# A change to a kernel

A Trainium2 kernel in raw Bass for eight cores. Each change is traced through the code before it is run; then its result is given, and at the end why.

## The inputs

From the reference program:

~~~python
D_MODEL = 1024
BATCH = 2
SEQ = 16384
DEPTH = 4
DEC_BATCH = 8
DEC_SEQ = 32
PAST_LEN = 4096
CHUNK = 64
D_MIX = D_MODEL
D_A = D_MIX // 2
N_A_HEADS = 4
A_HEAD_DIM = D_A // N_A_HEADS
GMLP_CHUNK = 128
D_B = D_MIX // 4
POOL_WINDOWS = (2, 4, 8, 16)
N_POOL_GROUPS = len(POOL_WINDOWS)
POOL_GROUP = D_B // N_POOL_GROUPS
POOL_HIST = max(POOL_WINDOWS) - 1
D_C = D_MIX - D_A - D_B
CONV_W = 3
CONV_HIST = CONV_W - 1
D_IN = 2 * D_A + D_B + 3 * D_C
D_FF = 11 * D_MODEL // 4
EPS = 1e-6
kernel_name = 'hybrid_stream_gmlp_pool_shortconv'
def setup_inputs(seed: int = 0) -> dict:
    key = jax.random.key(seed)
    ks = jax.random.split(key, 24)
    f32 = jnp.float32
    nrm = lambda k, s, sc: jax.random.normal(k, s, f32) * sc
    return {
        'x_prompt': nrm(ks[0], (BATCH, SEQ, D_MODEL), 1.0),
        'x_sample': nrm(ks[1], (DEC_BATCH, DEC_SEQ, D_MODEL), 1.0),
        'state_pool': nrm(ks[2], (DEPTH, DEC_BATCH, POOL_HIST, D_B), 1.0),
        'state_conv': nrm(ks[3], (DEPTH, DEC_BATCH, CONV_HIST, D_C), 1.0),
        'state_ffn_conv': nrm(ks[4], (DEPTH, DEC_BATCH, CONV_HIST, 2 * D_FF), 1.0),
        'norm1_g': 1.0 + nrm(ks[5], (DEPTH, D_MODEL), 0.02),
        'w_in': nrm(ks[6], (DEPTH, D_MODEL, D_IN), D_MODEL ** -0.5),
        'w_s': nrm(ks[7], (DEPTH, N_A_HEADS, GMLP_CHUNK, GMLP_CHUNK), 0.5 * GMLP_CHUNK ** -0.5),
        'b_s': 1.0 + nrm(ks[8], (DEPTH, N_A_HEADS, GMLP_CHUNK), 0.1),
        'w_pool': nrm(ks[9], (DEPTH, N_POOL_GROUPS, POOL_GROUP, POOL_GROUP), POOL_GROUP ** -0.5),
        'pool_scale': 1.0 + nrm(ks[10], (DEPTH, D_B), 0.1),
        'w_conv': nrm(ks[11], (DEPTH, CONV_W, D_C), CONV_W ** -0.5),
        'w_out': nrm(ks[12], (DEPTH, D_MIX, D_MODEL), D_MIX ** -0.5),
        'norm2_g': 1.0 + nrm(ks[13], (DEPTH, D_MODEL), 0.02),
        'w_up': nrm(ks[14], (DEPTH, D_MODEL, 2 * D_FF), D_MODEL ** -0.5),
        'w_fconv': nrm(ks[15], (DEPTH, CONV_W, 2 * D_FF), CONV_W ** -0.5),
        'b_fconv': nrm(ks[16], (DEPTH, 2 * D_FF), 0.02),
        'w_down': nrm(ks[17], (DEPTH, D_FF, D_MODEL), D_FF ** -0.5),
        'final_g': 1.0 + nrm(ks[18], (D_MODEL,), 0.02),
    }
~~~

## The kernel

This version passes the check below. Parts that the changes do not touch are left out, as marked.

~~~python
import numpy as np
import concourse.bass as bass
import concourse.mybir as mybir
from contextlib import ExitStack
from concourse.bass_utils import run_bass_kernel_spmd
F32 = mybir.dt.float32
BF16 = mybir.dt.bfloat16
F16 = mybir.dt.float16
ALU = mybir.AluOpType
AF = mybir.ActivationFunctionType
D = 1024
KC = 8
DEPTH = 4
DFF = 2816
NJ = 22
NCH = 44
# ... lines 17 to 20 left out
HALO = 384
GAP = 2
PX = 14
# ... lines 24 to 26 left out
NSLOT = 8
SLOT = KC * 256
# ... lines 29 to 45 left out
NCST = O_M01 + 2
class Tile:
    def __init__(self, idx, tok0, T, cut, last, out=None):
# ... lines 49 to 62 left out
        self.first = idx == 0
# ... lines 64 to 70 left out
    def n1(self, l):
        if self.first and l == 0:
# ... lines 73 to 85 left out
NBACK = 2
LEAD = NJ - NBACK
NSH = 5
DN_ORDER = [(m, gi) for gi in range(2) for m in range(2)] + [(m, gi) for m in range(2, NSH) for gi in range(2)] + \
    [(m, gi) for gi in range(2) for m in range(NSH, KC)]
OUT_KS = [0, 1, 2, 3, 6, 7, 4, 5]
# ... lines 92 to 98 stand in the diff
def seven(n):
    return n >= DEPTH and n % DEPTH < DEPTH - 1
def npos(n):
    return P_DN + (len(DN_SEVEN) if seven(n) else 2 * KC)
FIRST = [0]
for _n in range(5 * DEPTH):
# ... lines 105 to 111 stand in the diff
    mid = t.D[l] + half
    todo = [(j, [(a0, a1)], 0) for j in range(NFRONT)] + [(j, [(b0, b1)], 1) for j in range(NFRONT)]
    todo += [(j, [(a0, mid), (mid, b1)], 1) for j in range(NFRONT, LEAD)]
    todo += [(j, [(a0, a1)], 0) for j in range(LEAD, NJ)] + [(j, [(b0, b1)], 1) for j in range(LEAD, NJ)]
    out, at, had = [], 0, {}
    for p, (j, cols, ui) in enumerate(todo):
# ... lines 118 to 122 left out
        before = [had[s] for s in spots if s in had]
# ... lines 124 to 130 left out
        self.at = at
# ... lines 132 to 134 left out
class Line:
    def __init__(self, eng):
        self.eng = eng
        self.past = {}
        self.dma_start = eng.dma_start
    def wait_ge(self, sem, value):
        if self.past.get(sem.name, 0) < value:
            self.past[sem.name] = value
            self.eng.wait_ge(sem, value)
PE_SEMS = ["pin", "pv", "pu", "pmix", "pgate", "ppool", "pout", "pn", "pup", "pdn"]
ACT_SEMS = ["hist", "keep", "acc", "p", "seed", "vt", "vf", "u", "qc", "saved", "yp", "sq", "ln", "rs", "ev", "ups", "silu",
# ... lines 146 to 152 stand in the diff
    for _ in range(2):
        nc, counts = program(counts)
    return nc
def program(known):
    nc = bass.Bass("TRN2", target_bir_lowering=False)
    tiles = TILES
    TMAX = max(t.T for t in tiles)
# ... lines 160 to 162 left out
    def din(name, shape):
        return nc.dram_tensor(name, list(shape), F32, kind="ExternalInput").ap()
    def dout(name, shape):
        return nc.dram_tensor(name, list(shape), F32, kind="ExternalOutput").ap()
    xT = din("xT", [128, KC, NTOK + GAP + SAMP])
    cst_d = din("cst", [128, NCST])
# ... lines 169 to 181 left out
    w_dn_d = din("w_dn_r", [DEPTH, KC, 2, 128, BLK])
    seven_d = nc.dram_tensor("w_seven", [DEPTH - 1, KC // 2, 128, 7 * BLK], F16, kind="Internal").ap()
# ... lines 184 to 191 left out
    cst = sb("cst_t", [128, NCST], F32)
# ... lines 193 to 197 left out
    ring = sb("ring", [128, NSLOT, SLOT], BF16)
    xbuf = [sb("m_x0", [128, KC, TMAX], F32), sb("m_x1", [128, KC, T1], F32)]
# ... lines 200 to 208 left out
    fix = sb("fix", [128, DEPTH * NCH, 2], F32)
# ... lines 210 to 243 left out
    s_hid = cv.skip([128, NJ, TW], F16)
    s_f = [[cv.skip([128, 2, FW], F32) for _ in range(NF)] for _ in range(2)]
    s_end = cv.skip([128, 3, 448], F16)
    ub = (cv.top + 63) // 64 * 64
    cv.t = sb("union", [128, ub // 4], F32)
    u_b, vt, P, A1, A2, acc, Q, d_b = [cv.view(s) for s in (s_u, s_vt, s_P, s_A1, s_A2, s_acc, s_Q, s_d)]
    hid_t = cv.view(s_hid)
    first_sq = cv.view((s_hid[0], [128, KC, 512], BF16))
    end_t = cv.view(s_end)
# ... lines 253 to 259 stand in the diff
    nq = [cv.t[:, nqo + i * SQW:nqo + (i + 1) * SQW] for i in range(6)]
    ycf = ycat_t[:].rearrange("p a b -> p (a b)").bitcast(F32)
    yq = [ycf[:, i * SQW:(i + 1) * SQW] for i in range(7)]
    xflat = xbuf[1][:].rearrange("p a b -> p (a b)")
    ioff = [0]
    def ix(n, dt=F32):
# ... lines 266 to 281 left out
    ps = nc.alloc_psum_tensor("ps", [128, 8, 512], F32)
    def C(off, n=1):
        return cst[:, off:off + n]
    S = {}
    value = {}
    steps = {}
    def up(name, *step):
        value[name] = value.get(name, 0) + 1
        steps[(name,) + step] = value[name]
        return S[name], 1
    def up16(name, *step):
        value[name] = value.get(name, 0) + 16
        steps[(name,) + step] = value[name]
        return S[name], 16
    def at(name, *step):
        return S[name], known[(name,) + step] if known else 1
    def slot(n, pos):
        i = FIRST[n] + pos
        return ("fast%d" if seven(n) and pos >= P_DN else "ring%d") % (i % NSLOT), i
    def wview(n, pos):
        return (ring16 if pos >= P_DN else ring)[:, (FIRST[n] + pos) % NSLOT, :]
    def freed_by(n, pos):
        if pos < P_V:
            return "pin", n, 1, pos, 1
        if pos < P_U:
            return "pv", n, tiles[n // DEPTH].chunks(n % DEPTH)[-1][0] // 128
        if pos < P_GB:
            return "pu", n, 2 * (pos - P_U) + 1, 1
        if pos < P_OUT:
            return "pgate", n, 1, 1
        if pos < P_UP:
            return "pout", n, 1, 2 * (pos - P_OUT) + 1
        if pos < P_DN:
            pl = plan_of(tiles[n // DEPTH], n % DEPTH)
            return "pup", n, max(p for p, it in enumerate(pl) if it[0] == pos - P_UP), 1
        if seven(n):
            return ("pdn", n) + DN_SEVEN[pos - P_DN]
        return "pdn", n, 1, (pos - P_DN) // 2
    def w_source(n, pos):
# ... lines 321 to 329 left out
        if pos < P_DN:
            return w_up_d[l, pos - P_UP]
        if seven(n):
            c, q = DN_SEVEN[pos - P_DN]
            return seven_d[l, q][:, LEFT[c] * BLK:(LEFT[c] + 1) * BLK]
        return w_dn_d[l, (pos - P_DN) // 2, (pos - P_DN) % 2]
    def w_place(n, pos):
        return wview(n, pos)[:, 0:BLK] if pos >= P_DN else wview(n, pos)
    def sums(t, i):
        w = (t.T - t.D[0]) // 2
        if i < NPAIR - 1:
# ... lines 341 to 390 left out
    def dn_norm(n, gi):
        return ("n1", n + 1, gi) if n % DEPTH < DEPTH - 1 else ("nf", n // DEPTH, gi)
# ... lines 393 to 396 left out
    for t in tiles[:-1]:
        held[t.idx] = [("st%d" % (2 * t.idx % 4 + gi), 2 * t.idx + gi + 1) for gi in range(2)]
    def tensor_program(eng):
# ... lines 400 to 427 left out
        def h1_half(t, l, n, i, k):
            if t.first and l == 0 or i < 2:
                pe.wait_ge(*at("h", "n1", n, i, k))
        def mixer(t, l, n):
            T = t.T
            halves = t.halves(l)
            def project(gi, s_, j, steps_):
# ... lines 435 to 439 left out
                pe.wait_ge(*at(*slot(n, P_IN + s_)))
# ... lines 441 to 447 left out
            def v_chunk(t0, L):
# ... lines 449 to 451 left out
                for half in range(2):
                    pe.wait_ge(*at(*slot(n, P_V + half)))
                if t.first and l == 0:
# ... lines 455 to 481 left out
            for m in range(4):
                wv = wview(n, P_U + m // 2).rearrange("p (t k m) -> p t k m", t=2, k=KC)
                for gi, (c0, c1) in enumerate(halves):
                    b = take("u", n, m, gi)
                    bank_of["pu", n, m, gi] = b
                    pe.wait_ge(*at(*slot(n, P_U + m // 2)))
# ... lines 488 to 491 left out
            for gi, (q0, q1) in enumerate(halves):
                pieces = [(cs, max(cs, q0), min(cs + 128, q1)) for cs in range(q0 // 128 * 128, q1, 128)]
                banks = [take("ya", n, gi, hd) for hd in range(4)]
                pe.wait_ge(*at("prep", "bias"))
                o_ = l * BSW
                for hd in range(4):
# ... lines 498 to 500 left out
                    while i < len(pieces):
# ... lines 502 to 506 left out
                        elif a > cs or e_ < cs + 128:
# ... lines 508 to 522 left out
                pe.wait_ge(*at("prep", "mask"))
                for cs, a, e_ in pieces:
                    pe.wait_ge(*at("vt", n, cs // 128))
                for hd in range(4):
                    b = banks[hd]
                    for pi, (cs, a, e_) in enumerate(pieces):
# ... lines 529 to 537 left out
                for j in range(2):
                    b = take("yg", n, gi, j)
                    bank_of["pgate", n, gi, j] = b
                    pe.wait_ge(*at(*slot(n, P_GB)))
# ... lines 542 to 544 left out
                for j in range(2):
                    b = take("yp", n, gi, j)
                    bank_of["ppool", n, gi, j] = b
                    pe.wait_ge(*at("wp"))
# ... lines 549 to 553 left out
                for m in range(KC):
# ... lines 555 to 557 left out
                    pe.wait_ge(*at(*slot(n, P_OUT + m // 2)))
                    for i, k in enumerate(OUT_KS):
# ... lines 560 to 567 left out
        def ffn(t, l, n):
            lag = up_lag(t, l)
            done = 0
            for p, (j, cols, ui, fi, fh, _) in enumerate(plan_of(t, l)):
# ... lines 572 to 574 left out
                for t_ in range(2):
# ... lines 576 to 578 left out
                    for i, (a, e_) in enumerate(cols):
# ... lines 580 to 582 left out
                        pe.wait_ge(*at(*slot(n, P_UP + j)))
                        if a == 0:
                            if not t.first:
# ... lines 586 to 597 left out
            for p, (j, cols, ui, fi, fh, _) in enumerate(plan_of(t, l)):
# ... lines 599 to 605 left out
        def down(t, l, n, last_hid):
            opened = {}
            def part(m, gi, ka, kb):
# ... lines 609 to 613 left out
                for k in range(ka, kb):
                    wv = wview(n, P_DN + 2 * m + k % 2)
                    pe.wait_ge(*at(*slot(n, P_DN + 2 * m + k % 2)))
# ... lines 617 to 621 left out
            for g, (m, gi) in enumerate(DN_ORDER):
                if (m, gi) == (NSH + 1, 1):
                    ones(dn_norm(n, 0))
# ... lines 625 to 627 left out
                part(m, gi, LEAD if m < 2 else 0, NJ)
                if l == DEPTH - 1 and not t.last and g in (0, 2):
                    ones(("n1", n + 1, g // 2))
        def down_seven(t, l, n, last_hid):
            w = (t.T - t.D[l]) // 2
            where = {}
# ... lines 634 to 640 stand in the diff
                pe.wait_ge(*at(*slot(n, P_DN + DN_SEVEN.index((c, q)))))
                wv = wview(n, P_DN + DN_SEVEN.index((c, q)))
                if c == 2:
                    pe.wait_ge(*at("p1", n, q))
                if c == 3:
                    pe.wait_ge(*at("xpart" if q < 2 else "xd", n, q, 22))
                if c == 4:
                    pe.wait_ge(*at("xd" if q < 2 else "xpart", n, q, 22))
                for i in range(ia, ib):
                    if c == 1:
                        pe.wait_ge(*at("hid", n, last_hid[2 * i, 0]))
                    elif c == 2:
                        pe.wait_ge(*at("hid", n, last_hid[2 * i + 1, 0]))
                    elif c == 3:
                        pe.wait_ge(*at("hid", n, last_hid[2 * i + 1, 1]))
                    elif c == 5:
                        pe.wait_ge(*at("mixv" if i == NPAIR - 1 else "mixp", n, i, 1))
                    elif c == 6:
                        pe.wait_ge(*at("mixv", n, i, 2))
                    elif c == 7:
                        pe.wait_ge(*at("mixv" if i == NPAIR - 1 else "mixp", n, i, 3))
                    else:
                        pe.wait_ge(*at("mixv", n, i, 4))
                    if (c, q, i) == (5, 3, 5):
                        ones(dn_norm(n, 0))
                    mm = eng.matmul(ps[:, b, 0:w], wv[:, i * 128:(i + 1) * 128], right(t, c, i), start=c in (1, 5, 6, 7) and i == 0,
                                    stop=i == NPAIR - 1,
                                    skip_group_check=c in (2, 3, 4))
                if ib == NPAIR:
# ... lines 670 to 678 stand in the diff
            org[0] = t.base
            for l in range(DEPTH):
                mixer(t, l, t.idx * DEPTH + l)
                ffn(t, l, t.idx * DEPTH + l)
        ones(("nf", len(tiles) - 1, 1))
    def scalar_program(eng):
# ... lines 685 to 687 left out
        def square(nid, k, m=None):
            x = xbuf[tile_of(nid).idx % 2]
# ... lines 690 to 704 left out
            emptied[place] = ("add",) + nid + (k,) if k < KC - 2 else sum_step(nid)
            eng.activation(out=scratch(nid, si), in_=x[:, m, a:e_], func=AF.Square).then_inc(*up("sq", *nid, k))
        def root(nid):
            a, e_ = span(nid)
            act.wait_ge(*at("cst"))
# ... lines 710 to 714 left out
        def direct(nid, buf, off, step):
            x = xbuf[0]
            a, e_ = span(nid)
            for k in range(0, KC, step):
                if k == 0:
                    act.wait_ge(*at(*{0: ("xa",), 2: ("xc",), 1: ("xe",)}[nid[2]]))
                if k == 4 and nid[2] == 0:
                    act.wait_ge(*at("xb"))
                sq = eng.activation(out=buf[:, k, off:off + e_ - a], in_=x[:, k, a:e_], func=AF.Square)
            sq.then_inc(*up("dsa", *nid))
        def mixer(t, l, n):
# ... lines 726 to 728 left out
            if n:
                act.wait_ge(*at("pdn", n - 1, *((3, 3) if seven(n - 1) else (1, KC - 1))))
                if not t.first:
# ... lines 732 to 735 left out
            if not t.first:
                act.wait_ge(*at("keep", n - DEPTH))
# ... lines 738 to 743 left out
            def take_p(gi, j):
# ... lines 745 to 748 left out
                ins = eng.activation(out=P[:, j, 16 + c0:16 + e_], in_=ps[:, b, 0:e_ - c0], func=AF.Copy)
                if e_ < c1:
                    ins = eng.activation(out=P[:, j, 16 + PX + e_:16 + PX + c1], in_=ps[:, b, e_ - c0:c1 - c0], func=AF.Copy)
                ins.then_inc(*up("p", n, gi, j))
            def take_v(t0, L):
# ... lines 754 to 757 left out
                if t.last and L < 128:
                    if l:
                        act.wait_ge(*at("vst", l - 1))
# ... lines 761 to 811 left out
            for m in range(4):
                for gi, (c0, c1) in enumerate(halves):
# ... lines 814 to 816 left out
            for gi, (q0, q1) in enumerate(halves):
# ... lines 818 to 826 left out
        def ffn(t, l, n):
# ... lines 828 to 840 left out
            for p, (j, cols, ui, fi, fh, before) in enumerate(plan):
                np_, w = len(cols), cols[0][1] - cols[0][0]
                if p == 2 * NFRONT and not t.last:
                    act.wait_ge(*at("h", "n2", n, 1, KC - 1))
                    eng.activation(out=hhist[:, l, :, :], in_=h[:, :, T:T + 2], func=AF.Copy).then_inc(*up("keep", n))
# ... lines 846 to 871 left out
            for g, (m, gi) in enumerate(DN_ORDER):
                if (m, gi) == (NSH + 1, 1):
                    root(dn_norm(n, 0))
# ... lines 875 to 877 left out
                square(dn_norm(n, gi), m)
        def down_seven(t, l, n):
            w = (t.T - t.D[l]) // 2
            def first(q):
# ... lines 882 to 884 left out
            def summed(gi, k):
                m = SUM_ORDER[gi][k]
                act.wait_ge(*at("xd", n, m // 2, 10 * (m % 2 + 1) + gi + 1))
                square(dn_norm(n, gi), k, m)
            for q in range(2):
                first(q)
            for gi, k in ((0, 0), (1, 0), (0, 1), (1, 1), (1, 2), (0, 2), (1, 3), (0, 3)):
                summed(gi, k)
            for q in range(2, 4):
                act.wait_ge(*at("u2", n, q - 2))
                first(q)
# ... lines 896 to 898 left out
            root(dn_norm(n, 0))
            for k in range(5, KC):
                summed(1, k)
        eng.dma_start(out=xbuf[0][:, 4:8, 96:tiles[0].cin[0]], in_=xT[:, 4:8, 96:tiles[0].cin[0]]).then_inc(*up16("xb"))
# ... lines 903 to 910 left out
    def vector_program(eng):
        dve = Line(eng)
        def scale(nid, ka, kb):
            a, e_ = span(nid)
            t = tile_of(nid)
            x = xbuf[t.idx % 2]
            dve.wait_ge(*at("rs", *nid))
            for k in range(ka, kb):
                if nid == ("n1", 0, 1) and k == 0:
                    dve.wait_ge(*at("xe",))
                if nid == ("n1", 0, 2) and k == 0:
                    dve.wait_ge(*at("xc"))
# ... lines 923 to 932 left out
        def finish_sum(nid):
# ... lines 934 to 936 left out
            eng.tensor_tensor(out=pair, in0=pair, in1=last, op=ALU.add).then_inc(*up("pp", *nid))
            dve.wait_ge(*at("add", *nid, KC - 3))
            dve.wait_ge(*at("pp", *nid))
            eng.tensor_tensor(out=accb[:, acc_at[nid], 0:n], in0=total(nid), in1=pair, op=ALU.add).then_inc(*up("sumv", *nid))
        def masks():
# ... lines 942 to 947 left out
            eng.tensor_tensor(out=wsC[:], in0=wsCf[0:LC], in1=maskC[0:LC].rearrange("p (a b) -> p a b", a=1).broadcast_to([LC, nm, LC]),
                              op=ALU.mult).then_inc(*up("prep", "mask"))
            dve.wait_ge(*at("ie"))
            eng.tensor_copy(out=bsh, in_=bsf).then_inc(*up("prep", "b0"))
            dve.wait_ge(*at("prep", "b0"))
            eng.tensor_tensor(out=bsr, in0=bsf, in1=bsh, op=ALU.subtract).then_inc(*up("prep", "b1"))
            dve.wait_ge(*at("prep", "b1"))
            eng.tensor_scalar(out=bsf, in0=bsh, scalar1=C(O_M01), scalar2=None, op0=ALU.mult).then_inc(*up("prep", "b2"))
            dve.wait_ge(*at("prep", "b2"))
            eng.scalar_tensor_tensor(out=bs2[:], in0=bsr, scalar=C(O_M01 + 1), in1=bsf, op0=ALU.mult,
                                     op1=ALU.add).then_inc(*up("prep", "bias"))
        def sample_rows():
            wf = cst[:, O_WF:O_WF + DEPTH * NCH * 3].rearrange("p (c t) -> p c t", t=3)
            nn = DEPTH * NCH
            dve.wait_ge(*at("if"))
            eng.tensor_tensor(out=fix[:], in0=sffn, in1=wf[:, :, 0:1].broadcast_to([128, nn, 2]), op=ALU.mult).then_inc(*up("prep", "f0"))
            eng.tensor_tensor(out=ftmp, in0=sffn[:, :, 1:2], in1=wf[:, :, 1:2], op=ALU.mult).then_inc(*up("prep", "f1"))
            dve.wait_ge(*at("prep", "f1"))
            eng.tensor_tensor(out=fix[:, :, 0:1], in0=fix[:, :, 0:1], in1=ftmp, op=ALU.add).then_inc(*up("prep", "fix"))
        def mixer(t, l, n):
# ... lines 968 to 970 left out
            x = xbuf[t.idx % 2]
            def product(gi, j):
                c0, c1 = (Q0, t.cin[l]) if gi == 0 else (t.cin[l], T)
                dve.wait_ge(*at("acc", n, gi, j))
                dve.wait_ge(*at("pin", n, gi, 1, j))
                eng.tensor_tensor(out=Q[:, j, 2 + c0:2 + c1], in0=ps[:, bank_of["pin", n, gi, 1, j], 0:c1 - c0], in1=acc[:, j, c0:c1],
                                  op=ALU.mult).then_inc(*up("q", n, gi, j))
            lag = in_lag(t, l)
            for g in range(6):
                if g == lag:
                    for nid in late_norm(n):
                        scale(nid, 0, KC)
                if g in (2, 3):
                    product(0, g - 2)
            if n == 0:
                scale(("n1", 0, 2), 0, KC)
                scale(("n1", 0, 1), 0, KC)
                masks()
            if n == 1:
                sample_rows()
            for j in range(2):
                product(1, j)
            for j in range(2):
                wc = O_WCV + (l * 2 + j) * 3
                dve.wait_ge(*at("qc", n, j))
                if t.last:
                    dve.wait_ge(*at("seed", n, 1))
                eng.scalar_tensor_tensor(out=acc[:, j, M:T], in0=Q[:, j, 1 + M:1 + T], scalar=C(wc + 1), in1=acc[:, j, M:T], op0=ALU.mult,
                                         op1=ALU.add).then_inc(*up("conv", n, j, 0))
                dve.wait_ge(*at("conv", n, j, 0))
                eng.scalar_tensor_tensor(out=acc[:, j, M:T], in0=Q[:, j, M:T], scalar=C(wc), in1=acc[:, j, M:T], op0=ALU.mult,
                                         op1=ALU.add).then_inc(*up("conv", n, j, 1))
            dve.wait_ge(*at("saved", n, 0))
            dve.wait_ge(*at("conv", n, 1, 1))
            for j in range(2):
                for half in range(2):
# ... lines 1007 to 1009 left out
                    for (a, e_, o) in ([(M, s0, 0), (s0, T, PX)] if t.last else [(M, T, 0)]):
                        ins = eng.scalar_tensor_tensor(out=d_b[p0:p1, j, a:e_], in0=src[p0:p1, j, 16 + o + a:16 + o + e_],
                                                       scalar=cst[p0:p1, O_INVW + j:O_INVW + j + 1],
                                                       in1=P[p0:p1, j, 16 + o + a:16 + o + e_], op0=ALU.mult, op1=ALU.subtract)
                    if t.first:
                        a0 = 16 + HALO
                        ins.then_inc(*up("dif", n, j, half, 0))
                        dve.wait_ge(*at("dif", n, j, half, 0))
                        dve.wait_ge(*at("pool", n, 3))
                        eng.tensor_tensor(out=src[p0:p1, j, a0:a0 + 16], in0=src[p0:p1, j, a0:a0 + 16],
                                          in1=cst[p0:p1, O_INVC + 16 * j:O_INVC + 16 * j + 16],
                                          op=ALU.mult).then_inc(*up("dif", n, j, half, 1))
                        dve.wait_ge(*at("dif", n, j, half, 1))
                        ins = eng.tensor_tensor(out=d_b[p0:p1, j, HALO:HALO + 16], in0=src[p0:p1, j, a0:a0 + 16],
                                                in1=P[p0:p1, j, a0:a0 + 16], op=ALU.subtract)
                    ins.then_inc(*up("dif", n, j, half))
            for gi, (q0, q1) in enumerate(halves):
# ... lines 1027 to 1031 left out
                for j in range(2):
                    if t.last:
                        dve.wait_ge(*at("vst", l))
# ... lines 1035 to 1038 left out
                for m in range(KC):
# ... lines 1040 to 1043 left out
                    eng.tensor_tensor(out=x[:, m, q0:q1], in0=ps[:, bank_of["pout", n, gi, m], 0:q1 - q0], in1=x[:, m, q0:q1],
                                      op=ALU.add).then_inc(*up("xo", n, gi, m))
                finish_sum(("n2", n, gi))
        def ffn(t, l, n):
            x = xbuf[t.idx % 2]
            plan = plan_of(t, l)
            lag = up_lag(t, l)
            for p, (j, cols, ui, fi, fh, _) in enumerate(plan):
# ... lines 1052 to 1054 left out
                for t_ in range(2):
                    b, c = bank_of["pup", n, p, t_], t_ * NJ + j
                    wo = O_WF + (l * NCH + c) * 3
                    buf = fscr[t_][fi][:, fh:fh + np_, 0:w]
                    dve.wait_ge(*at("ev", n, p, t_))
                    eng.scalar_tensor_tensor(out=buf, in0=ps[:, b:b + np_, 1:w + 1], scalar=C(wo + 1), in1=buf, op0=ALU.mult,
                                             op1=ALU.add).then_inc(*up("tap", n, p, t_, 1))
# ... lines 1062 to 1070 stand in the diff
                        for i_ in range(i):
                            mix(t, n, i_)
                    mix(t, n, i)
            if seven(n):
# ... lines 1075 to 1080 stand in the diff
                    scale(dn_norm(n, 0), 0, KC)
# ... lines 1082 to 1087 stand in the diff
                    finish_sum(dn_norm(n, gi))
                    if gi == 0 and t.first and l < DEPTH - 1 and t.V[l + 1] < HALO:
                        a0 = t.V[l + 1]
                        eng.tensor_scalar(out=x[:, :, a0:HALO], in0=x[:, :, a0:HALO], scalar1=C(O_FLAG), scalar2=None,
                                          op0=ALU.mult).then_inc(*up("flag", n))
                        dve.wait_ge(*at("flag", n))
        def mix(t, n, i):
# ... lines 1095 to 1097 left out
            eng.tensor_tensor(out=t2, in0=b22, in1=t1, op=ALU.subtract).then_inc(*up("mixv", n, i, 2))
            dve.wait_ge(*at("mixv", n, i, 2))
            eng.tensor_tensor(out=t4, in0=b21, in1=t2, op=ALU.subtract).then_inc(*up("mixv", n, i, 4))
        def mix_all(t, n, i, p):
# ... lines 1102 to 1104 left out
            eng.tensor_tensor(out=t3, in0=b22, in1=t1, op=ALU.subtract).then_inc(*up("mixv", n, i, 3))
            dve.wait_ge(*at("mixv", n, i, 3))
            eng.tensor_tensor(out=t1, in0=t1, in1=b11, op=ALU.subtract).then_inc(*up("mixv", n, i, 1))
            dve.wait_ge(*at("mixv", n, i, 1))
            eng.tensor_tensor(out=t2, in0=b22, in1=t1, op=ALU.subtract).then_inc(*up("mixv", n, i, 2))
            dve.wait_ge(*at("mixv", n, i, 2))
            eng.tensor_tensor(out=t4, in0=b21, in1=t2, op=ALU.subtract).then_inc(*up("mixv", n, i, 4))
        def down_seven(t, l, n, x):
            w = (t.T - t.D[l]) // 2
            def grow(q, part, c, name="xd"):
# ... lines 1115 to 1121 left out
                eng.tensor_tensor(out=x[:, m, c0:c1], in0=ps[:, bank_of["pdn", n, c, q], 0:w], in1=x[:, m, c0:c1],
                                  op=ALU.add).then_inc(*up(name, n, q, part))
            def second(q):
# ... lines 1125 to 1128 left out
                eng.tensor_tensor(out=fscr[0][1][:, q % 2, 0:w], in0=ps[:, bank_of["pdn", n, 6, q], 0:w], in1=fscr[0][0][:, q % 2, 0:w],
                                  op=ALU.add).then_inc(*up("u2", n, q))
# ... lines 1131 to 1145 left out
            for q in range(2, 4):
                grow(q, 21, 4)
            finish_sum(dn_norm(n, 0))
            for q in range(2, 4):
                grow(q, 22, 5)
            scale(dn_norm(n, 0), 0, KC)
# ... lines 1152 to 1165 stand in the diff
        eng.memset(ones_b[:], 1.0).then_inc(*up("init", "ones"))
        nid = ("n1", 0, 0)
        a, e_ = span(nid)
        for k in range(1, KC, 2):
            dve.wait_ge(*at("xa" if k < 4 else "xb"))
            ins = eng.tensor_tensor(out=first_sq[:, k, 0:e_ - a], in0=xbuf[0][:, k, a:e_], in1=xbuf[0][:, k, a:e_], op=ALU.mult)
        ins.then_inc(*up("dsv", *nid))
        dve.wait_ge(*at("cst"))
# ... lines 1174 to 1180 left out
    def gpsimd_program(eng):
        pool = Line(eng)
        def load(i):
            if i >= len(WHERE):
                return
            n, pos = WHERE[i]
# ... lines 1187 to 1193 stand in the diff
        def add(nid, k):
            s = total(nid)
            if 1 <= k < KC - 2:
                pool.wait_ge(*at("sq", *nid, k))
                if k > 1:
                    pool.wait_ge(*at("add", *nid, k - 1))
                eng.tensor_tensor(out=s, in0=s, in1=scratch(nid, square_at[nid, k]), op=ALU.add).then_inc(*up("add", *nid, k))
        def mixer(t, l, n):
            F = t.F[l]
            W = 16 + t.T + t.px
            for s_ in range(3):
                refill(n, P_IN + s_)
# ... lines 1206 to 1209 left out
            eng.tensor_tensor(out=A1[:, :, F + 1:W], in0=P[:, :, F + 1:W], in1=P[:, :, F:W - 1], op=ALU.add).then_inc(*up("pool", n, 0))
            pool.wait_ge(*at("pool", n, 0))
            eng.tensor_tensor(out=A2[:, :, F + 3:W], in0=A1[:, :, F + 3:W], in1=A1[:, :, F + 1:W - 2], op=ALU.add).then_inc(*up("pool", n, 1))
            pool.wait_ge(*at("pool", n, 1))
            eng.tensor_tensor(out=A1[:, 1, F + 7:W], in0=A2[:, 1, F + 7:W], in1=A2[:, 1, F + 3:W - 4], op=ALU.add).then_inc(*up("pool", n, 2))
            pool.wait_ge(*at("pool", n, 2))
            eng.tensor_tensor(out=A2[:, 1, F + 15:W], in0=A1[:, 1, F + 15:W], in1=A1[:, 1, F + 7:W - 8], op=ALU.add).then_inc(*up("pool", n, 3))
            for pos in range(P_V, P_GB):
                refill(n, pos)
            for gi in range(2):
                if gi == 1:
                    refill(n, P_GB)
                for m in range(KC):
                    add(("n2", n, gi), m)
                    if gi == 1 and m % 2 == 1:
                        refill(n, P_OUT + m // 2)
        def ffn(t, l, n):
# ... lines 1227 to 1239 left out
            def mix(i):
                b11, b12, b21, b22 = parts(t, i)
                t2, t3, t4 = sums(t, i)
                if i == 0 and l == 0:
                    for st in held[t.idx - 1]:
                        pool.wait_ge(*at(*st))
                for p_ in range(len(plan)):
                    if plan[p_][0] in (2 * i, 2 * i + 1):
                        pool.wait_ge(*at("hid", n, p_))
                eng.tensor_tensor(out=t3, in0=b22, in1=b12, op=ALU.subtract).then_inc(*up("mixp", n, i, 3))
                pool.wait_ge(*at("mixp", n, i, 3))
# ... lines 1251 to 1259 stand in the diff
                        if p == 2 * NFRONT:
                            for i in range(NFRONT // 2):
                                mix(i)
                        elif p > 2 * NFRONT and plan[p - 1][0] % 2 and len(plan[p - 1][1]) == 2:
                            mix(plan[p - 1][0] // 2)
                if np_ == 2 and crossing:
                    nid, k = crossing.pop(0)
                    add(nid, k)
                    if k == KC - 1:
# ... lines 1269 to 1271 left out
                        eng.tensor_tensor(out=pair, in0=pair, in1=end, op=ALU.add).then_inc(*up("add", *nid, KC - 2))
                        pool.wait_ge(*at("add", *nid, KC - 2))
                        eng.tensor_tensor(out=accb[:, acc_at[nid], 0:w1], in0=total(nid), in1=pair, op=ALU.add).then_inc(*up("sump", *nid))
                if last and ui == 1:
                    a0 = t.T - SAMP - cols[-1][0]
                    for t_ in range(2):
                        buf = fscr[t_][fi][:, fh + np_ - 1, a0:a0 + 2]
                        pool.wait_ge(*at("prep", "fix"))
                        pool.wait_ge(*at("tap", n, p, t_))
                        eng.tensor_tensor(out=buf, in0=buf, in1=fix[:, l * NCH + t_ * NJ + j, :], op=ALU.add).then_inc(*up("fixed", n, p, t_))
                if ui == 1:
                    refill(n, P_UP + j)
            gate(len(plan) - 1)
            if seven(n):
                x = xbuf[t.idx % 2]
                def spread(q, part):
# ... lines 1288 to 1292 left out
                    eng.tensor_tensor(out=x[:, m, c0:c1], in0=x[:, m, c0:c1], in1=fscr[0][1][:, q % 2, 0:c1 - c0],
                                      op=ALU.add).then_inc(*up("xu", n, q, part))
                for q0 in (0, 2):
                    for q, part in ((q0, 22), (q0 + 1, 22), (q0, 12), (q0, 21), (q0 + 1, 12), (q0 + 1, 21)):
                        spread(q, part)
                    if q0 == 0:
                        for pos in range(12):
# ... lines 1300 to 1308 stand in the diff
                if gi == 1:
# ... lines 1310 to 1323 stand in the diff
        eng.dma_start(out=wpool[:], in_=wpool_d).then_inc(*up16("wp"))
        for i in range(5, NSLOT):
            load(i)
        for t in tiles:
            org[0] = t.base
            for l in range(DEPTH):
                mixer(t, l, t.idx * DEPTH + l)
                ffn(t, l, t.idx * DEPTH + l)
    def sync_program(eng):
        sp = Line(eng)
        def store(dst, src):
            i = nst[0] % 4
            nst[0] += 1
            eng.dma_start(out=dst, in_=src).then_inc(*up16("st%d" % i, nst[0]))
            return "st%d" % i, nst[0]
        def load_x(t):
            x = xbuf[t.idx % 2]
            for i, (c0, c1) in enumerate([(0, t.cin[0]), (t.cin[0], t.T)]):
                for st in held.get(t.idx - 2, []):
                    sp.wait_ge(*at(*st))
# ... lines 1344 to 1349 stand in the diff
            a, e_ = max(c0, HALO if t.first else 0), min(c1, t.nreal)
            o0 = t.tok0 + a - HALO
            step = 2 if t.last and gi == 1 else KC
            for k in range(0, KC, step):
                sp.wait_ge(*at("fin", "nf", t.idx, gi, k + step - 1))
                store(yT_d[:, k:k + step, o0:o0 + e_ - a], x[:, k:k + step, a:e_])
# ... lines 1356 to 1358 left out
        eng.dma_start(out=xbuf[0][:, 0:4, 96:ca], in_=xT[:, 0:4, 96:ca]).then_inc(*up16("xa"))
        eng.dma_start(out=cst[:], in_=cst_d).then_inc(*up16("cst"))
        eng.dma_start(out=xbuf[0][:, :, 0:96], in_=xT[:, :, 0:96]).then_inc(*up16("xc"))
        eng.dma_start(out=xbuf[0][:, :, ca:tiles[0].T], in_=xT[:, :, ca:tiles[0].T]).then_inc(*up16("xe",))
        for pos in (3, 4):
            sp.wait_ge(*at(*slot(0, pos)))
        for i_, (dst, src) in zip("abcdefgh", [
                (wsTf, wsT_d), (maskt, mask_d), (wsCf[0:LC], wsC_d), (maskC[0:LC], maskC_d), (bsf, bs2_d), (sffn, sffn_d),
                (pso[:, :, 1, :, :], spool_d), (qso[:, :, 1, :, :], sconv_d)]):
            eng.dma_start(out=dst, in_=src).then_inc(*up16("i" + i_))
        for t in tiles:
            for l in range(DEPTH):
                n = t.idx * DEPTH + l
                if l == 0 and t.idx:
# ... lines 1373 to 1391 stand in the diff
            save_y(t, 0)
        nlast = NLAY - 1
        sp.wait_ge(*at("saved", nlast, 1))
        eng.dma_start(out=o_pool, in_=pso[:]).then_inc(*up16("misc", 0))
        eng.dma_start(out=o_conv, in_=qso[:]).then_inc(*up16("misc", 1))
        sp.wait_ge(*at("ups", nlast, NCH - 1))
        eng.dma_start(out=o_ffn, in_=upst[:]).then_inc(*up16("misc", 2))
        save_y(tiles[-1], 1)
        for i in range(4):
            sp.wait_ge(S["st%d" % i], value["st%d" % i])
        sp.wait_ge(*at("misc", 2))
        sp.wait_ge(*at("vst", DEPTH - 1))
    turn = 0
    for n in range(NLAY):
# ... lines 1406 to 1409 left out
        seq += [dn_norm(n, 0), dn_norm(n, 1)]
# ... lines 1411 to 1413 left out
    with ExitStack() as es:
        for n_ in PE_SEMS + ACT_SEMS + DVE_SEMS + POOL_SEMS + DMA_SEMS:
            S[n_] = es.enter_context(nc.semaphore(n_))
# ... lines 1417 to 1438 left out
def prep_shared(inp):
# ... lines 1440 to 1454 left out
    sh["w_dn_r"] = np.ascontiguousarray(wd).reshape(DEPTH, KC, 2, 128, BLK)
# ... lines 1456 to 1478 left out
    wp = f("w_pool")
    wpb = np.zeros((128, DEPTH, 2, 128), np.float32)
    for j in range(2):
        for half in range(2):
            wpb[half * 64:(half + 1) * 64, :, j, half * 64:(half + 1) * 64] = wp[:, 2 * j + half].transpose(1, 0, 2)
# ... lines 1484 to 1509 left out
def run(inp):
# ... lines 1511 to 1516 left out
    sp = np.asarray(inp["state_pool"], np.float32)
# ... lines 1518 to 1522 left out
    for c in range(8):
# ... lines 1524 to 1531 left out
        m["cst"] = prep_cst(inp, i == 0)
        spool = np.zeros((128, DEPTH, 2, 16), np.float32)
        spool[:, :, :, 1:] = sp[:, c].reshape(DEPTH, 15, 2, 128).transpose(3, 0, 2, 1)
# ... lines 1535 to 1568 left out
~~~

## The check

Each version is built for the chip and then run in the instruction-level simulator with its race detector on. The run must end, and the outputs must be finite and agree with the reference within bounds. A version can fail by a data race, a semaphore race, a deadlock, NaN or inf, wrong values, a read of memory that it has not written, or a refusal by the build. The simulator fills memory that was never written with NaN and refuses most reads of bytes that still belong to an earlier tile. The race detector takes semaphore waits and drains, with what follows from them, as order. Queue order serves between TensorE's matmuls and transposes, except in the row-tile case below; on another engine it does not order a compute instruction's write after an earlier compute instruction's read, whatever the distance. It also counts as data races, when nothing orders them, two engines on one PSUM bank and 32-partition quadrant, reads included; two matmuls from different row tiles of one tiling mode into one bank and quadrant; and two Pool instructions in which different Q7 cores both read or both write the same 16 partitions, the cores being counted from each operand's start partition. A wait on an engine's compute instruction covers its earlier compute instructions. Most reads of SBUF or PSUM bytes last written under another tensor's name are refused, padding included.

## Change 1, to the kernel above

~~~diff
--- before.py
+++ after.py
@@ -92,7 +92,7 @@
 P_IN, P_V, P_U, P_GB, P_OUT, P_UP, P_DN = 0, 3, 5, 7, 8, 12, 34
 NPAIR = NJ // 2
 BLK = NPAIR * 128
-A11, A12, A22, S1, S2, S3, S4, A21 = range(8)
+A11, A12, A22, S1, S2, S3, S4 = range(7)
 LEFT = {1: A11, 2: A12, 3: S4, 4: A22, 5: S1, 6: S2, 7: S3}
 DN_SEVEN = [(1, 0), (1, 1), (5, 0), (5, 1), (6, 0), (6, 1), (2, 0), (7, 0), (2, 1), (7, 1), (3, 0), (4, 0), (3, 1), (4, 1),
             (1, 2), (1, 3), (6, 2), (6, 3), (2, 2), (7, 2), (2, 3), (7, 3), (4, 2), (4, 3), (5, 2), (5, 3), (3, 2), (3, 3)]
@@ -105,7 +105,7 @@
     FIRST.append(FIRST[-1] + npos(_n))
 WHERE = [(_n, _p) for _n in range(5 * DEPTH) for _p in range(npos(_n))]
 SUM_ORDER = {0: [0, 2, 1, 3, 4, 6, 5, 7], 1: [1, 3, 0, 2, 5, 7, 4, 6]}
-PREP = [(DEPTH // 4 + q // 7, q % 7 * 4, q // 4, q % 4) for q in range(4 * (DEPTH - 1))]
+BLEND_AT = {-1: (0, 1), 7: (2,), 11: (3,)}
 def plan_of(t, l):
     (a0, a1), (b0, b1) = t.outs(l)
     half = (t.T - t.D[l]) // 2
@@ -146,7 +146,7 @@
             "dsa", "p1"]
 DVE_SEMS = ["init", "dsv", "prep", "q", "conv", "dif", "ya", "yg", "xo", "xd", "pp", "sumv", "h", "tap", "fin", "flag", "mixv", "blend", "xpart", "u2"]
 POOL_SEMS = ["pool", "add", "sump", "hid", "fixed", "mixp", "xu"]
-DMA_SEMS = ["ring%d" % i for i in range(NSLOT)] + ["fast%d" % i for i in range(NSLOT)] + ["cst", "wp", "xa", "xb", "xc", "xe", "xl0", "xl1", "vst", "misc", "raw", "put"] + \
+DMA_SEMS = ["ring%d" % i for i in range(NSLOT)] + ["fast%d" % i for i in range(NSLOT)] + ["cst", "wp", "xa", "xb", "xc", "xe", "xl0", "xl1", "vst", "misc", "kept", "put"] + \
     ["i" + c for c in "abcdefgh"] + ["st%d" % i for i in range(4)]
 def build():
     counts = {}
@@ -253,7 +253,7 @@
     ring16 = ring[:].bitcast(F16)
     sums_t = [xb[:].rearrange("p a b -> p (a b)").bitcast(F16)[:, 0:3 * (NPAIR - 1) * 448].rearrange(
         "p (s i c) -> p s i c", s=3, i=NPAIR - 1) for xb in xbuf]
-    stage = xbuf[1][:].rearrange("p a b -> p (a b)").bitcast(F16)[:, 0:8 * BLK].rearrange("p (b c) -> p b c", b=8)
+    stage = xbuf[1][:].rearrange("p a b -> p (a b)").bitcast(F16)[:, 0:8 * BLK].rearrange("p (a b c) -> p a b c", a=2, b=4)
     org = [0]
     u_b, P, A1, A2, acc, Q, d_b, hid, ycat = [Cols(b_, org) for b_ in (u_b, P, A1, A2, acc, Q, d_b, hid_t, ycat_t)]
     fscr = [[cv.view(s) for s in row] for row in s_f]
@@ -634,7 +634,7 @@
             def product(c, q, ia, ib):
                 if ia == 0 and c in (1, 5, 6, 7):
                     where[c, q] = take(*{1: ("xd", n, q, 11), 5: ("xd", n, q, 12), 6: ("u2", n, q), 7: ("xd", n, q, 21)}[c])
-                elif c in (2, 3, 4):
+                elif ia == 0:
                     where[c, q] = where[{2: 1, 3: 5, 4: 7}[c], q]
                 b = where[c, q]
                 bank_of["pdn", n, c, q] = b
@@ -670,9 +670,12 @@
                     mm.then_inc(*up("pdn", n, c, q))
             for c, q in DN_SEVEN[:4]:
                 product(c, q, 0, NPAIR - 1)
-            for c, q in DN_SEVEN[:4]:
+            for c, q in DN_SEVEN[:2]:
                 product(c, q, NPAIR - 1, NPAIR)
-            for c, q in DN_SEVEN[4:]:
+            product(*DN_SEVEN[4], 0, NPAIR - 1)
+            for c, q in DN_SEVEN[2:5]:
+                product(c, q, NPAIR - 1, NPAIR)
+            for c, q in DN_SEVEN[5:]:
                 product(c, q, 0, NPAIR)
         direct(("n1", 0, 0), first_sq, 0)
         for t in tiles:
@@ -1062,9 +1065,6 @@
                     dve.wait_ge(*at("tap", n, p, t_, 1))
                     eng.scalar_tensor_tensor(out=buf, in0=ps[:, b:b + np_, 0:w], scalar=C(wo), in1=buf, op0=ALU.mult,
                                              op1=ALU.add).then_inc(*up("tap", n, p, t_))
-                for k, (l_, p_, lw, q) in enumerate(PREP):
-                    if t.first and (l, p) == (l_, p_ + 3):
-                        blend(k)
                 if seven(n) and p >= 2 * NFRONT + 3 and p % 2 and p < len(plan) - 1:
                     i = (p - 3 - NFRONT) // 2
                     if i == NFRONT // 2:
@@ -1075,6 +1075,10 @@
                 mix_all(t, n, NPAIR - 1, len(plan) - 1)
                 down_seven(t, l, n, x)
                 return
+            sums_too = t.first and l < DEPTH - 1
+            if sums_too:
+                for q in BLEND_AT[-1]:
+                    blend(l, q)
             for g, (m, gi) in enumerate(DN_ORDER):
                 c0, c1 = dn_cols(n, gi)
                 if (m, gi) == (NSH + 1, 1):
@@ -1082,6 +1086,9 @@
                 dve.wait_ge(*at("pdn", n, gi, m))
                 eng.tensor_tensor(out=x[:, m, c0:c1], in0=ps[:, bank_of["pdn", n, gi, m], 0:c1 - c0], in1=x[:, m, c0:c1],
                                   op=ALU.add).then_inc(*up("xd", n, gi, m))
+                if sums_too:
+                    for q in BLEND_AT.get(g, ()):
+                        blend(l, q)
                 if l == DEPTH - 1 and not t.last and g in (0, 2):
                     scale(("n1", n + 1, g // 2), 0, KC)
                 if m == KC - 1:
@@ -1152,14 +1159,19 @@
             for q in range(2, 4):
                 grow(q, 12, 3)
             finish_sum(dn_norm(n, 1))
-        def blend(k):
-            dve.wait_ge(*at("raw", k))
-            eng.tensor_tensor(out=stage[:, S1], in0=stage[:, A21], in1=stage[:, A22], op=ALU.add).then_inc(*up("blend", k, 1))
-            eng.tensor_tensor(out=stage[:, S3], in0=stage[:, A11], in1=stage[:, A21], op=ALU.subtract).then_inc(*up("blend", k, 3))
-            dve.wait_ge(*at("blend", k, 1))
-            eng.tensor_tensor(out=stage[:, S2], in0=stage[:, S1], in1=stage[:, A11], op=ALU.subtract).then_inc(*up("blend", k, 2))
-            dve.wait_ge(*at("blend", k, 2))
-            eng.tensor_tensor(out=stage[:, S4], in0=stage[:, A12], in1=stage[:, S2], op=ALU.subtract).then_inc(*up("blend", k, 4))
+        def blend(n, q):
+            for pos in range(P_DN + 4 * q, P_DN + 4 * q + 4):
+                dve.wait_ge(*at(*slot(n, pos)))
+            if n or q > 1:
+                dve.wait_ge(*at("put", *divmod(4 * n + q - 2, 4)))
+            a11, a12, a21, a22 = [w_place(n, P_DN + 4 * q + b) for b in range(4)]
+            s1, s2, s3, s4 = [stage[:, q % 2, b] for b in range(4)]
+            eng.tensor_tensor(out=s1, in0=a21, in1=a22, op=ALU.add).then_inc(*up("blend", n, q, 1))
+            eng.tensor_tensor(out=s3, in0=a11, in1=a21, op=ALU.subtract).then_inc(*up("blend", n, q, 3))
+            dve.wait_ge(*at("blend", n, q, 1))
+            eng.tensor_tensor(out=s2, in0=s1, in1=a11, op=ALU.subtract).then_inc(*up("blend", n, q, 2))
+            dve.wait_ge(*at("blend", n, q, 2))
+            eng.tensor_tensor(out=s4, in0=a12, in1=s2, op=ALU.subtract).then_inc(*up("blend", n, q, 4))
         eng.memset(phist[:], 0.0)
         eng.memset(qhist[:], 0.0)
         eng.memset(hhist[:], 0.0).then_inc(*up("init", "hist"))
@@ -1187,7 +1199,11 @@
             if seven(n) and pos >= P_DN:
                 return
             if i >= NSLOT:
-                pool.wait_ge(*at(*freed_by(*WHERE[i - NSLOT])))
+                n_, pos_ = WHERE[i - NSLOT]
+                pool.wait_ge(*at(*freed_by(n_, pos_)))
+                if n_ < DEPTH - 1 and pos_ >= P_DN:
+                    pool.wait_ge(*at("blend", n_, (pos_ - P_DN) // 4, 4))
+                    pool.wait_ge(*at("kept", n_, (pos_ - P_DN) // 4))
             eng.dma_start(out=w_place(n, pos), in_=w_source(n, pos)).then_inc(*up16(*slot(n, pos)))
         def refill(n, pos):
             load(FIRST[n] + pos + NSLOT)
@@ -1251,9 +1267,6 @@
                 eng.tensor_tensor(out=b12, in0=b12, in1=b11, op=ALU.subtract).then_inc(*up("mixp", n, i, 1))
             for p, (j, cols, ui, fi, fh, _) in enumerate(plan):
                 np_, w = len(cols), cols[0][1] - cols[0][0]
-                for k, (l_, p_, lw, q) in enumerate(PREP):
-                    if t.first and (l, p) == (l_, p_):
-                        fetch(k, lw, q)
                 if p:
                     gate(p - 1)
                     if seven(n):
@@ -1300,9 +1313,15 @@
                             refill(n, P_DN + pos)
                         for gi, k in ((0, 0), (1, 0), (0, 1), (1, 1), (1, 2), (0, 2), (1, 3), (0, 3)):
                             add(dn_norm(n, gi), k)
-                for gi, k in ((0, 4), (0, 5), (0, 6), (0, 7), (1, 4), (1, 5), (1, 6), (1, 7)):
-                    add(dn_norm(n, gi), k)
-                for pos in range(12, len(DN_SEVEN)):
+                add(dn_norm(n, 0), 4)
+                for pos in range(12, 22):
+                    refill(n, P_DN + pos)
+                add(dn_norm(n, 0), 5)
+                for pos in range(22, 26):
+                    refill(n, P_DN + pos)
+                for k in (4, 5):
+                    add(dn_norm(n, 1), k)
+                for pos in range(26, len(DN_SEVEN)):
                     refill(n, P_DN + pos)
                 return
             for g, (m, gi) in enumerate(DN_ORDER):
@@ -1310,14 +1329,6 @@
                     refill(n, P_DN + 2 * m)
                     refill(n, P_DN + 2 * m + 1)
                 add(dn_norm(n, gi), m)
-        def fetch(k, lw, q):
-            if k:
-                pool.wait_ge(*at("put", k - 1))
-            else:
-                pool.wait_ge(*at("prep", "fix"))
-            for b, m, par in ((A11, 2 * q, 0), (A12, 2 * q, 1), (A21, 2 * q + 1, 0), (A22, 2 * q + 1, 1)):
-                ins = eng.dma_start(out=stage[:, b], in_=w_dn_d[lw, m, par])
-                ins.then_inc(*up16("raw", k))
         pool.wait_ge(*at("xa"))
         for i in range(5):
             load(i)
@@ -1344,6 +1355,14 @@
                 if t.idx > 1:
                     sp.wait_ge(*at("pdn", (t.idx - 1) * DEPTH + DEPTH - 2, 3, 3))
                 eng.dma_start(out=x[:, :, c0:c1], in_=xT[:, :, t.tok0 + c0:t.tok0 + c1]).then_inc(*up16("xl%d" % i, t.idx))
+        def keep(n, q):
+            for b, pos in ((A11, 0), (A12, 1), (A22, 3)):
+                sp.wait_ge(*at(*slot(n, P_DN + 4 * q + pos)))
+                eng.dma_start(out=seven_d[n, q][:, b * BLK:(b + 1) * BLK], in_=w_place(n, P_DN + 4 * q + pos)).then_inc(*up16("kept", n, q))
+        def put(n, q):
+            sp.wait_ge(*at("blend", n, q, 4))
+            sp.wait_ge(*at("blend", n, q, 3))
+            eng.dma_start(out=seven_d[n, q][:, S1 * BLK:], in_=stage[:, q % 2].rearrange("p b c -> p (b c)")).then_inc(*up16("put", n, q))
         def save_y(t, gi):
             x = xbuf[t.idx % 2]
             c0, c1 = t.outs(DEPTH - 1)[gi]
@@ -1373,19 +1392,23 @@
                     save_y(tiles[t.idx - 1], 1)
                 if l == DEPTH - 1 and not t.last:
                     if t.first:
-                        sp.wait_ge(*at("put", len(PREP) - 1))
+                        sp.wait_ge(*at("put", DEPTH - 2, 3))
                     load_x(tiles[t.idx + 1])
                 if t.last:
                     sp.wait_ge(*at("vf", n))
                     eng.dma_start(out=o_v[:, l, :], in_=vf[t.T - t.chunks(l)[-1][0] - SAMP:t.T - t.chunks(l)[-1][0], :]).then_inc(
                         *up16("vst", l))
-                for k, (l_, p_, lw, q) in enumerate(PREP):
-                    if t.first and l_ == l:
-                        sp.wait_ge(*at("blend", k, 3))
-                        sp.wait_ge(*at("blend", k, 4))
-                        eng.dma_start(out=seven_d[lw, q], in_=stage[:, 0:7].rearrange("p b c -> p (b c)")).then_inc(*up16("put", k))
+                if t.first and l < DEPTH - 1:
+                    keep(n, 0)
+                    keep(n, 1)
+                    put(n, 0)
+                    put(n, 1)
+                    for q in (2, 3):
+                        keep(n, q)
+                        put(n, q)
                 if seven(n):
-                    sp.wait_ge(*at("put", len(PREP) - 1))
+                    sp.wait_ge(*at("put", l, 3))
+                    sp.wait_ge(*at("kept", l, 3))
                     for pos in range(P_DN, npos(n)):
                         sp.wait_ge(*at(*freed_by(*WHERE[FIRST[n] + pos - NSLOT])))
                         eng.dma_start(out=w_place(n, pos), in_=w_source(n, pos)).then_inc(*up16(*slot(n, pos)))
~~~

### Trace

1. Hunks in order.
- `A21` leaves the constants; `S1..S4` stay 3..6.
- `PREP` goes; `BLEND_AT` says after which down group the first tile blends quarter q.
- Semaphore `raw` is replaced by `kept`.
- `stage` becomes [128, 2, 4, BLK] F16 over the same 8*BLK elements of `xbuf[1]`.
- `down_seven` on TensorE: the `where` condition changes to `elif ia == 0`; product (6,0) is issued earlier.
- The DVE up-loop loses blends; the first tile's down loop gains them; `blend` reads ring slots.
- Pool: `load` gains waits on `blend` and `kept`; `fetch` goes; refills and adds at the end of `ffn` are reordered.
- SP: `keep` and `put` write `seven_d`; waits change.

2. Layout. BLK = 11*128 = 1408. `seven_d[l, q]` holds 7*1408 elements. `keep` writes blocks 0, 1, 2 (A11, A12, A22); `put` writes from 3*1408 to the end, 4 blocks. `stage[:, q % 2]` gives [128, 4, 1408], flattened to 5632. Stage order s1..s4 maps to blocks 3..6 = S1, S2, S3, S4. `LEFT` reads indices 0..6, so every block is written. The dtype is F16 on both sides (`ring16`, `stage`, `seven_d`), so SP's DMAs cast nothing, as HWDGE requires under the Trainium skill's DMA page.

3. Which position holds which block? Old `fetch`: A11 = (2q,0), A12 = (2q,1), A21 = (2q+1,0), A22 = (2q+1,1). `w_source` maps pos-P_DN = 4q+b to m = 2q+b//2, par = b%2. So b = 0..3 gives A11, A12, A21, A22. `keep` takes 0, 1, 3; `blend` unpacks in that order. For n = 0..3, `seven(n)` is false, so these are the sixteen plain positions, and n = l for the first tile.

4. TensorE `where`. For c in (1,5,6,7) with ia = 0, `take` runs. For c in (2,3,4) every product comes from the last loop with ia = 0, so `elif ia == 0` copies the bank. For ia = 10 nothing is set, and `where[c, q]` exists from the first part. Previously ia = 10 with c = 1 or 5 also skipped both branches. Equivalent.

5. Product order. DN_SEVEN[:4] = (1,0),(1,1),(5,0),(5,1); [4] = (6,0). New order: the four at 0..10, then (1,0),(1,1) at 10..11, (6,0) at 0..10, then DN_SEVEN[2:5] = (5,0),(5,1),(6,0) at 10..11, then DN_SEVEN[5:]. Each pair is covered once. Takes stay in the order 1,1,5,5,6, as before; (6,0) is only moved before the tails of (5,0) and (5,1).
(6,0) takes a fifth bank while the groups of (5,0) and (5,1) are open. Where `take` waits on a release and that release depends on (5,0), a cycle could result. Previously the take for (6,0) came after the tails of c = 1 and c = 5, so the bank's release could have depended on them only if a bank were reused within five takes. There are 8 banks. The body of `take` is left out; with rotation, the fifth take reuses a bank three before the first one here, held by earlier up products.
Those are released by the up taps. The banks of the last up products are released by DVE taps up to p = len(plan)-1, which come before `mix_all`. `mix_all` waits on `hid`, not on `pdn`, and ACT's `first(q)` follows its own up work. No release of an up bank needs c = 5.
(6,0) waits `mixv` 2 for i < 10, written by `mix` on DVE before `mix_all`. Closed by those waits.

6. Slot of (6,0). Its load on SP waits `freed_by` for the block 8 positions back, an up weight of the same layer (pos 30, j = 26-... = P_UP+22-4). All up products precede `down_seven` on TensorE. Closed. The next reuse of fast slots: pos 8 needs position 0's `pdn` (1,0), and completion in new order is still (1,0),(1,1),(5,0),(5,1),(6,0). A wait on a matmul covers the earlier ones, so waits remain sound.

7. Who loads the slots in layer n = 0..2 after the down blocks? Eight down blocks occupy the eight slots at a time. `load(i)` for i with WHERE[i-8] = (n_, pos_), pos_ ≥ P_DN, waits `freed_by` (`pdn`, n, 1, m), then `blend` (n, q, 4), then `kept` (n, q).
For the ring overwrite after the reads by blend: s1 reads a21, a22; s3 reads a11, a21; s2 reads a11; s4 reads a12. Does `blend 4` complete after all of them? s4 is last in the DVE program, and a wait on it covers earlier ones by the check's rule. Closed.

8. `kept` counts. Three DMAs each call `up16("kept", n, q)`; the last step value is 16*3*(4n+q+1). `at` returns the last recorded value for (kept, n, q), which is the full sum of all DMAs so far. Could the full sum be met by others' increments? Waiting for a value 48(4n+q+1) while later keeps are in flight: `keep(n,0)`, then `keep(n,1)` are issued with no wait for the first to land. Then, with `kept` counting increments of both, the value 48 can be reached by some increments of keep(0,1) before all of keep(0,0) landed.
The Trainium skill's DMA page says exactly this: two DMAs in flight sharing one semaphore let "wait sem ≥ 16·(k+1)" pass early because later engines fill the count. Does anything hold keep(0,1) until keep(0,0) landed?

9. Trace keep(0,0). It waits slot(0, 34), DMA; slot 35, DMA; slot 37, DMA. Then keep(0,1) waits slots 38, 39, 41. Slots for positions 34..41 are eight consecutive ring entries, all loaded by `load` for pos 26..33's release, that is from the up refills. None of these loads requires `kept(0,0)`, because position 38's predecessor is pos 30, an up weight. So keep(0,1)'s DMAs can be in flight together with keep(0,0)'s. Pool then waits `at("kept", 0, 0)` = 48 at the load of position 42.
Increments meeting 48: three of keep(0,0) at 16 each, plus three of keep(0,1). On a slow first DMA, keep(0,1)'s can satisfy 48 while keep(0,0) is unfinished.

10. Does an order exist that hides this? SP's later `put(0,0)` waits `blend`, not `kept`. Between `keep(n, 0)` and `keep(n, 1)` no line waits `kept`. For q = 2: keep(n,2) waits slot(n, 42), whose load waited `kept(n,0)` only, while keep(n,1) may still be in flight; the load of positions 46..49 waits `kept(n,1)`. So `kept(n,1)` (96 at n = 0) can also be mixed with keep(n,2). The pattern repeats.

11. Would the detector call it? The wait for 48 can be met by different increments: the definition of a semaphore race. Compare passing semaphores: `ring%d` and `fast%d` are per slot, with one DMA in flight; `st%d` rotates over four; `up16("raw", k)` had four DMAs but `fetch` k waited `put` k-1, so each batch was serial. `misc` increments steps 0, 1, 2 without waits on `misc` between them, yet only the final count is waited on, which needs every increment. `kept` at an intermediate count is different.

12. `put`: put(0,0) waits `blend`, then put(0,1) follows. Are these in flight together, with an intermediate count awaited? blend(0,2) waits `put` (0,0) = 16 via `divmod(4n+q-2, 4)`. put(0,1) is issued after blend(0,1), without waiting put(0,0). So the wait for 16 on `put` can also be met by a mix. put(0,0) and put(0,1) carry 16 each; no wait separates them. The same race applies to `stage[:, 0]`, which blend(0,2) overwrites while put(0,0) may still read.

13. Data consequence. The early wait would let a load overwrite a ring slot still read by keep, or blend overwrite `stage` in flight: an unordered access as well. Yet both stem from a wait that different increments can meet, on `kept` first (Pool's load of position 42, step `kept` 0,0) or `put`.

14. Remaining places. Deadlock: load of position 42 needs `pdn`(0,1,0), blend(0,0), kept(0,0); blend(0,0) and blend(0,1) come before the DVE down loop and need only the first eight slots. In DN_ORDER, g = 7 is (3,1), so `pdn` of m = 0..3 is past; blend 2 needs positions 42..45 and put(0,0). TensorE's m = 4 and 5 products do not need blend. g = 11: DN_ORDER[10..12] = gi 0 of m = 5, 6, 7, then gi 1. blend(3) at g = 11 after (6,0) needs positions 46..49, m = 6, 7, whose loads need `pdn` (1, 2) and (1, 3), blend 1 and `kept` 1. No cycle.

15. Other orders. seven(n) loads wait `put(l,3)` and `kept(l,3)`, but `at` there gives totals for layer l; for the later tiles all first-tile keeps have been issued. `kept(0,3)` = 192 could be met before everything landed, again by later keeps. `load_x` for tile 1 waits put(2,3), the final count, so `stage` over `xbuf[1]` is free. In Pool's tail, `add` k = 6, 7 are no-ops by `1 <= k < KC - 2`, so dropping them loses nothing.

16. Weighing. The certain fault lies in `up16("kept", n, q)` and `up16("put", n, q)`: batches in flight together share one semaphore, and intermediate totals are awaited. It does not depend on values. The refused event is the wait at 48 or 16 that other DMAs' increments can meet, ahead of any data race derived from it. The forecast is a semaphore race.

Verdict before the run: it fails with a semaphore race (chance of passing: 10 in 100).

### Result

The version failed with a data race.

~~~text
RaceCondition: Single-core race (core 0)
WRITE(m_x1) without proper synchronization with prior op WRITE(m_x1) that updates if to 16, but this WRITE only waited on if >= 0. The prior op is SDMA packets on HWDGE queue of SP (qSPDynamicHW) engines 0,1,2,3,4,5,6,7,8,9,10,11,12,13,14,15 (#9 on engine 0).
Prior Instruction I-57126 :  SP DMACopy out=[dt.float32@m_x1_set+4860:[[7168, 128], [1, 352]]] in=[dt.float32@sffn_set:[[352, 128], [1, 352]]] queue=qSPDynamicHW mode=Copy oob_is_err=True cce_op=AluOpType.bypass single_packet=False ant_dge_precooked=True  update:S[if]+=16
Current Instruction I-42289 : DVE TensorTensor out=[dt.float16@m_x1_set+8448:[[14336, 128], [1, 1408]]] in=[dt.float16@ring_set+12288:[[16384, 128], [1, 1408]], dt.float16@ring_set:[[16384, 128], [1, 1408]]] op=AluOpType.subtract  update:S[blend]++1
~~~

## Trying a fix

The message names SP's DMA of `sffn` into `m_x1` (fp32 4860 to 5211, `update:S[if]+=16`) and a DVE subtract writing fp16 elements 8448 to 9855 of the same buffer, with `if` waited at 0. 8448 is 6 * 1408, so this is s3 of `blend(0, 1)`; in fp32 it covers 4224 to 4927 and overlaps `sffn`. The old `fetch(0)` waited for `prep` step `fix`. The change blends already at n = 0, while `sample_rows()` reads `sffn` at n = 1, so its data would be destroyed too. The repair here consumes `sffn` first and waits for `fix`; a bare wait on `if` would leave the values wrong. Steps 8 to 12 of the trace rightly found a second slip: unserialised `kept` and `put` batches with intermediate counts awaited. Here SP waits for each previous batch.

~~~diff
--- before.py
+++ after.py
@@ -990,6 +990,4 @@
                 scale(("n1", 0, 1), 0, KC)
                 masks()
-            if n == 1:
-                sample_rows()
             for j in range(2):
                 product(1, j)
@@ -1077,4 +1075,7 @@
                 return
             sums_too = t.first and l < DEPTH - 1
+            if n == 0:
+                sample_rows()
+                dve.wait_ge(*at("prep", "fix"))
             if sums_too:
                 for q in BLEND_AT[-1]:
@@ -1357,8 +1358,12 @@
                 eng.dma_start(out=x[:, :, c0:c1], in_=xT[:, :, t.tok0 + c0:t.tok0 + c1]).then_inc(*up16("xl%d" % i, t.idx))
         def keep(n, q):
+            if n or q:
+                sp.wait_ge(*at("kept", *divmod(4 * n + q - 1, 4)))
             for b, pos in ((A11, 0), (A12, 1), (A22, 3)):
                 sp.wait_ge(*at(*slot(n, P_DN + 4 * q + pos)))
                 eng.dma_start(out=seven_d[n, q][:, b * BLK:(b + 1) * BLK], in_=w_place(n, P_DN + 4 * q + pos)).then_inc(*up16("kept", n, q))
         def put(n, q):
+            if n or q:
+                sp.wait_ge(*at("put", *divmod(4 * n + q - 1, 4)))
             sp.wait_ge(*at("blend", n, q, 4))
             sp.wait_ge(*at("blend", n, q, 3))
~~~

`sample_rows()` now waits for `if` and saves its result in `fix` before the first blend, and the wait on `fix` covers earlier DVE reads of the parked inputs. Each `kept` or `put` batch follows the landing of the previous one, so intermediate counts have one meaning. The new SP waits need only DMAs already issued, so no cycle appears. The remaining risk is another left-out reader of `m_x1` or a fault in the reordered tail. Chance of passing: 80 in 100.

The patched version passed the check.

The run confirms that the patched order and counts pass the check; the version was not run on a chip. The patch cures the fault and keeps ring-fed blending. It gives up overlap between successive `kept` batches and between successive `put` DMAs. No run tested the two SP waits alone, so their need rests on the code. The printed code shows no further place to mend; that no left-out line uses the parked bytes too late rests on the passing run.

## Why change 1 failed

The rule comes from the message and the check: outside TensorE's matmuls and transposes, two writes to the same bytes need a wait or an explicit drain between them, and a last reader must finish before the bytes are reused. Before the change, the first fetch waited for `fix`, each later one waited for the `put` before it, and the blends ran in layers 1 and 2.

By the code a chip would be harmed: `s3` and `s4` of quarter 1 cover all 352 floats before `sample_rows` reads them.

The trace in hindsight. Step 1 lists "`fetch` goes" without the wait it held, and no later step asks who used the bytes under `stage` before the first blend. Step 15, "so `stage` over `xbuf[1]` is free", checks only the end of its life, against `load_x`; the start was assumed. The clues were `xflat = xbuf[1][:]` followed by `ix`, and `if n == 1: sample_rows()`, which comes after layer 0's blends.

Step 16 therefore ranked the wrong fault first. The shared counts of `kept` and `put` in steps 8 to 12 are a separate hazard by the Trainium skill's DMA page, and no run reported it. The patched version lacks it: each later batch is issued only after the counts of the earlier one have arrived.

Step 15 is also wrong that `kept(0,3)` = 192 could be met by later keeps. `keep(1, 0)` waits for position 34 of layer 1, which Pool loads only after its own wait for `kept` (0, 3), so the first 192 counts come from layer 0's twelve DMAs alone.

Step 5's "three before the first one" should be four under its rotation of eight banks. Step 6's "j = 26-..." is garbled; position 30 is up block 18. Step 14's "m = 4 and 5 products do not need blend" does not hold for blend 0: they read positions 42 to 45, whose loads wait for `blend` (n, 0, 4). No cycle follows, since the first blends come before the DVE down loop.

To carry over. When scratch laid over another buffer is first written earlier, or the block holding its first wait is deleted, list what else was loaded into those bytes and check that each load has landed and its last reader has finished before the new first write.
